# A change to a kernel

A Trainium2 kernel in raw Bass. Each change is traced through the code before it is run; then its result is given, and at the end why.

## The inputs

From the reference program:

~~~python
D_MODEL = 1024
BATCH = 1
SEQ = 512
DEPTH = 2
N_MIXERS = 2
N_A_LAYERS = (DEPTH + N_MIXERS - 1) // N_MIXERS
N_B_LAYERS = DEPTH // N_MIXERS
SSM_EXPAND = 2
D_INNER = SSM_EXPAND * D_MODEL
HEAD_DIM = 64
N_HEADS = D_INNER // HEAD_DIM
N_GROUPS = 4
HEADS_PER_GROUP = N_HEADS // N_GROUPS
D_STATE = 128
SSM_CONV = 4
CONV_DIM = D_INNER + 2 * N_GROUPS * D_STATE
D_IN_PROJ = 2 * D_INNER + 2 * N_GROUPS * D_STATE + N_HEADS
CHUNK = 128
DT_MIN = 0.001
DT_MAX = 0.1
CONV_KERNEL = 31
D_FF = -(-8 * D_MODEL // (3 * 256)) * 256
EPS = 1e-5
DEPTH_2 = 1
A_Q_HEADS = 8
A_KV_HEADS = 2
A_GROUP = A_Q_HEADS // A_KV_HEADS
WINDOW = 128
BLOCK = 128
B_HEADS = 4
B_VDIM = 2 * HEAD_DIM
A_WIDTH = A_Q_HEADS * HEAD_DIM
B_WIDTH = B_HEADS * B_VDIM
D_FF_2 = 256 * ((8 * D_MODEL // 3 + 255) // 256)
ROPE_THETA = 10000.0
EPS_2 = 1e-6
N_MOD = 9
NEG = -1e30
IN_COLS = sum(SPLIT_SIZES)
SPLIT_POINTS = tuple(int(v) for v in np.cumsum(SPLIT_SIZES)[:-1])
_drawn_inputs = setup_inputs
def setup_inputs(seed=0):
    out = dict(first_inputs(seed))
    for name, value in second_inputs(seed + 1).items():
        if name != "x":
            out[name + "_2"] = value
    return out
def setup_inputs(seed=0):
    import zlib
    import numpy as np
    out = dict(_drawn_inputs(seed))
    spreads = {}
    factors = {'cv_norm': 2.712,
     'cv_b_pw1': 6.397,
     'cv_dw_b': 3.545,
     'cv_ln_b': 6.996,
     'cv_b_pw2': 4.243,
     'b_mod_2': 3.29,
     'norm_ffn1_2': 8.0,
     'norm_mix_2': 8.0,
     'qn_a_2': 8.0,
     'kn_a_2': 22.417,
     'sink_a_2': 8.0,
     'qn_b_2': 8.0,
     'kn_b_2': 8.0,
     'lam_q1_2': 64.0,
     'lam_k1_2': 64.0,
     'lam_q2_2': 8.0,
     'lam_k2_2': 8.0,
     'subln_b_2': 64.0,
     'norm_ffn2_2': 24.181}
    for name, (base, spread) in spreads.items():
        noise = np.random.default_rng([zlib.crc32(name.encode()), seed]).standard_normal(out[name].shape)
        drawn = base * np.exp(spread * noise) if base else spread * noise
        out[name] = __import__('jax').numpy.asarray(drawn.astype(out[name].dtype))
    for name, factor in factors.items():
        out[name] = (out[name] * factor).astype(out[name].dtype)
    return out
~~~

## The kernel

This version passes the check below. Parts that the changes do not touch are left out, as marked.

~~~python
from contextlib import ExitStack
import numpy as np
import concourse.bass as bass
from concourse import mybir
F32 = mybir.dt.float32
F32R = mybir.dt.float32r
I32 = mybir.dt.int32
ACT = mybir.ActivationFunctionType
ALU = mybir.AluOpType
AX = mybir.AxisListType
MUL, ADD, SUB, MAX, MIN = ALU.mult, ALU.add, ALU.subtract, ALU.max, ALU.min
P = 128
T = 512
# ... lines 14 to 18 left out
NX = 16
K = 31
# ... lines 21 to 148 left out
    def at(self, *key):
        if self.known is None:
            return None, 0
        name, n = self.known[key]
        return self.sems[name], n
# ... lines 154 to 171 left out
    def wait_ge(self, sem, value):
        if value > 0 and value > self.passed.get(id(sem), 0):
            self.passed[id(sem)] = value
            self.e.wait_ge(sem, value)
def build(nc, dram, steps):
    at, noted = steps.at, steps.noted
    stream = []
    with ExitStack() as ctx:
# ... lines 180 to 184 left out
        XH = sb("XH", [P, NX, T], F32R)
        XL = sb("XL", [P, NX, T], F32R)
# ... lines 187 to 202 left out
        s_pe, s_act, s_dve, s_pool = sem("s_pe"), sem("s_act"), sem("s_dve"), sem("s_pool")
# ... lines 204 to 213 left out
        tmp = [tmpm[:, i, :] for i in range(4)]
# ... lines 215 to 224 left out
        def ps(*key):
            return banks[noted("bank", *key)][:, :]
        def cols(a, j):
            return a[:, j:j + 1]
# ... lines 229 to 250 left out
        tokv = alloc(3 * P).rearrange("p (k c n) -> p k c n", k=3, c=4)
        eT = alloc(P).rearrange("p (c n) -> p c n", c=4)
        smallv = alloc(8)
        sel_f = alloc(32)
        place[0] = 0
        ff_t = [alloc(T) for _ in range(4)]
        mod_ring = [alloc(P * NT) for _ in range(3)]
        silu_t = alloc(P * NT)
        crow = arena[:, NA - P * NT:NA]
        place[0] = 0
        W = K - 1 + T + 2
        xp = [alloc(W) for _ in range(NT)]
        cv = [alloc(T) for _ in range(NT)]
        cgl = [alloc(T) for _ in range(3)]
# ... lines 265 to 270 stand in the diff
        ka, va = alloc(T), alloc(T)
        qkb = [[alloc(T) for _ in range(3)] for _ in range(2)]
        sa = [alloc(T) for _ in range(NT)]
        aT = alloc(4 * T)
        tx = [alloc(T) for _ in range(3)]
        gb = tx[0:2] + qa + qkb[0][0:2]
        eB = [alloc(T) for _ in range(2)]
        eA = [alloc(3 * P), acc0, tmp[3]]
        cs = arena[:, NA - 2 * T:NA].rearrange("p (k n) -> p k n", k=2)
        cos, sin = cs[:, 0, :], cs[:, 1, :]
        mixc = arena[:, NA - 2 * T - NM:NA - 2 * T]
        assert place[0] <= NA - 2 * T - NM
        blk, rot, maskA = mixc[:, 0:2], mixc[:, 2:130], vec[:, 0:384]
# ... lines 284 to 293 left out
        for hd in range(4):
            DST |= {(n, hd): qkb[hd % 2][i] for i, n in enumerate("qkv")}
        hcw, hcb, lam = der[:, 0:96], der[:, 96:120], der[:, 120:124]
        hb, hg, hlb = der[:, 0:8], der[:, 8:16], der[:, 16:24]
# ... lines 298 to 329 left out
        SQ = {x: k for k, x in enumerate(SQ_LIST)}
# ... lines 331 to 360 left out
        def pe_program(e):
# ... lines 362 to 389 left out
            def linear(keys, tiles, slots, ready, of, between=None, eager=False):
                bs = [bank(k, o) for k, o in zip(keys, of if isinstance(of, list) else [of] * len(keys))]
                for i, x in enumerate(slots):
                    if between:
                        between(i)
                    if eager and i == 0:
                        first = [weights(t[0]) for t in tiles]
                        w.wait_ge(*at("xhi", *ready(0)[1:]))
                        for b, (wh, wl, c, ends) in zip(bs, first):
                            e.matmul(b, wl, XH[:, x, :], start=True, stop=False)
                            e.matmul(b, wh, XH[:, x, :], start=False, stop=False)
                        w.wait_ge(*at(*ready(0)))
                        for b, (wh, wl, c, ends) in zip(bs, first):
                            p = e.matmul(b, wh, XL[:, x, :], start=False, stop=False)
                            if ends:
                                p.then_inc(*did(("used", c)))
                        continue
                    for key, b, t in zip(keys, bs, tiles):
                        wh, wl, c, ends = weights(t[i])
                        w.wait_ge(*at(*ready(i)))
                        e.matmul(b, wh, XH[:, x, :], start=i == 0, stop=False)
                        e.matmul(b, wh, XL[:, x, :], start=False, stop=False)
                        p = e.matmul(b, wl, XH[:, x, :], start=False, stop=i == len(slots) - 1)
                        marks = [("used", c)] if ends else []
                        if i == len(slots) - 1:
                            marks.append(("sum", *key))
                            steps.note(("chunk", *key), c)
                        if marks:
                            p.then_inc(*did(*marks))
# ... lines 419 to 427 left out
            def sum_of(s, of, second=False):
# ... lines 429 to 436 left out
                token_sums(b, tmp[3], one, False, True).then_inc(*did(("sum", s, "f")))
                if second:
                    w.wait_ge(*at("sq2", s, 7))
                    token_sums(b2, tmp[1], one, False, True).then_inc(*did(("sum", s, "f2")))
# ... lines 441 to 559 left out
            def ffn(n):
                gate, up, down = ffn_tiles(n)
# ... lines 562 to 569 left out
                linear([("gate", n, 0), ("up", n, 0), ("gate", n, 1), ("up", n, 1)], [gate(0), up(0), gate(1), up(1)], X8,
# ... lines 571 to 579 left out
                def back(g, of=ANY):
                    js = GROUPS[g]
                    for m in range(NT):
                        linear([("down", n, g, m)], [[down(j, m) for j in js]], [8 + 4 * (g % 2) + i for i in range(len(js))],
                               lambda i: ("x", "a", n, js[i]), of)
                for g, js in enumerate(GROUPS):
                    for j in js:
                        if j >= 2:
                            linear([("gate", n, j)], [gate(j)], X8, x_at, ANY)
                            linear([("up", n, j)], [up(j)], X8, x_at, ANY)
# ... lines 590 to 605 left out
            def conformer():
# ... lines 607 to 610 left out
                halves = (slice(0, 64), slice(64, 128))
                def taps(i, k0, k1):
                    if k0 == 0:
                        a = {3: 0, 4: 2, 5: 4, 6: 0, 7: 2}[i]
                        tap_banks[i] = bank(("tap", i, 0), (a,)), bank(("tap", i, 1), (a + 1,))
                    a0 = by_pe.index(i) * W
                    w.wait_ge(*at("xp_lo", i))
                    for k in range(k0, k1, 2):
                        wh, wl, c, ends = weights(("taps", 0, i, k))
                        last = k == TAPS[i] - 2
                        for n, (d, x) in enumerate(((wh, fh), (wh, fl), (wl, fh))):
                            for r, b in zip(halves, tap_banks[i]):
                                p = e.matmul(b, d[r, :], x[r, a0 + k + 1:a0 + k + 1 + T], start=k + n == 0, stop=last and n == 2)
                        if ends or last:
                            p.then_inc(*did(*([("used", c)] if ends else []), *([("sum", "tap", i)] if last else [])))
                CB, XB = (0, 1, 2, 3, 4), (5, 6, 7)
                tap_banks = {}
                linear([("pw", 0, 8), ("pw", 0, 0), ("pw", 0, 9), ("pw", 0, 1)], [pw1(8), pw1(0), pw1(9), pw1(1)], X8, x_at,
# ... lines 629 to 632 left out
                for i in range(2, NT):
                    linear([("pw", 0, 8 + i)], [pw1(8 + i)], X8, x_at, CB)
                    linear([("pw", 0, i)], [pw1(i)], X8, x_at, XB if i < IN_PSUM else CB)
                def mean_of_first(i):
                    w.wait_ge(*at("cv", i))
                    p = token_sums(mean0, cv[i], one, i == LN_ORDER[0], i == LN_ORDER[3])
                    if i == LN_ORDER[3]:
                        p.then_inc(*did(("sum", "mean", 0)))
                def mean_of(i):
                    w.wait_ge(*at("cen", i))
                    p = token_sums(mean, cv[i], one, i == LN_ORDER[4], i == LN_ORDER[7])
                    if i == LN_ORDER[7]:
                        p.then_inc(*did(("sum", "mean", 1)))
                def squares_of(i):
                    w.wait_ge(*at("csq", i))
                    token_sums(var, tmp[LN_ORDER.index(i) % 4], one, i == LN_ORDER[0], i == LN_ORDER[7]).then_inc(
# ... lines 649 to 653 left out
                for k, i in enumerate((0, 1, 3, 4)):
# ... lines 655 to 663 left out
                for k, i in enumerate((0, 1, 3, 4)):
# ... lines 665 to 669 left out
                    mean_of(i)
                    squares_of(i)
                w.wait_ge(*at("mean", 1))
                spread(("mw", 1), small("mean", 1), (0,))
                w.wait_ge(*at("var"))
                bank(("t", 0), (1,))
                bank(("t", 1), (7,))
                spread(("vw", 0), small("var"), (2,))
                def y_at(i):
                    return "x", "cv", i
                def pw2(m):
                    return column("cv_w_pw2", 0, m)
                B2 = (3, 4, 5, 6)
# ... lines 683 to 689 stand in the diff
                def x_at(i):
                    return "x", "n1", i
                sum_of("s5", ANY)
                w.wait_ge(*at("rstd", "s5"))
                spread(("s5", "w"), small("s5"), ANY)
                w.wait_ge(s_mix, 32)
                def tiles(n, i):
                    c = {"ka": 4, "va": 5, "q": 6, "k": 10, "v": 14, "ga": 18, "gb": 26}
                    return two(i) if n == "qa" else column("w_in_2", 0, c[n] + i)
                linear([("ka", 0), ("va", 0), ("qa", 0), ("qa", 1)],
                       [tiles("ka", 0), tiles("va", 0), tiles("qa", 0), tiles("qa", 1)], X8, x_at, ANY)
                def turning(n, i):
                    b = bank(("rot", n, i), ANY)
                    w.wait_ge(*at("xs", n, i))
                    e.matmul(b, rot, X_AT[n, i], start=True, stop=True).then_inc(*did(("sum", "rot", n, i)))
                for what, n, i in mixer_order():
                    if what == "l" and n == "ba":
                        linear([("ba", i)], [[("w_branch_a_2", 0, ((64 * k, 64), (64 * (k + 4), 64)), ((i * P, P),))
                                              for k in range(4)]], [8, 9, 10, 11], lambda k: ("x", "oa", k), ANY)
                    elif what == "l":
                        linear([(n, i)], [tiles(n, i)], X8, x_at, ANY)
                    elif what in ("k1", "q1"):
                        b = bank(("tf", n, i), ANY)
                        w.wait_ge(*at("sqr", n, i))
                        token_sums(b, tmp[SQ[n, i] % 2], blk, True, True).then_inc(*did(("sum", "tf", n, i)))
# ... lines 715 to 724 left out
                    elif what == "sA":
                        hd, qb = n, i
                        t, half = hd % 4, slice(64 * (hd // 4), 64 * (hd // 4) + 64)
# ... lines 728 to 751 left out
                    elif what == "sB":
# ... lines 753 to 756 left out
                        for t in range(2):
                            half = slice(64 * t, 64 * t + 64)
# ... lines 759 to 778 left out
                for m in range(NT):
                    linear([("bb", m)], [[wt("w_branch_b_2", 0, k, m) for k in range(4)]], [12, 13, 14, 15],
                           lambda k: ("x", "ob", k), ANY)
                bank(("acc", "s6"), ANY)
                for m in range(NT):
                    linear([("wo", m)], [column("w_out_2", 0, m)], X8, lambda i: ("x", "m", i), ANY)
# ... lines 785 to 791 left out
        def act_program(e):
# ... lines 793 to 796 left out
            def round_weights(*key, ahead=AHEAD):
                while rounded[0] <= min(noted("chunk", *key) + ahead, CHUNKS - 1):
                    c = rounded[0]
                    rounded[0] += 1
                    if hi_on_act(c):
# ... lines 802 to 804 left out
                        A(WH[:, c % NSPL, :], raw[:, c % NRAW, :], ACT.Copy).then_inc(*did(("hi", c)))
            def sum_squares(s, m):
                v, gain, j = SUMS[s]
                w.wait_ge(*h_at(v, m))
                if gain:
                    if m == 0 and BEFORE[s]:
                        w.wait_ge(*at(*BEFORE[s]))
                    A(XH[:, m, :], h[:, m, :], ACT.Copy, scale=V(gain, j + m)).then_inc(*did(("xhi", s, m)))
                if m == 0:
                    A(ps("acc", s) if s != "s0" else acc0, h[:, m, :], ACT.Square).then_inc(*did(("sq", s, m)))
                else:
                    if m > 2:
                        w.wait_ge(*at("acc", s, m - 2))
                    A(tmp[2 + m % 2], h[:, m, :], ACT.Square).then_inc(*did(("sq", s, m)))
                if s == "s4":
# ... lines 820 to 822 left out
                    A(ps("acc2", s) if m == 0 else tmp[m % 2], h[:, m, :], ACT.Square, scale=g).then_inc(*did(("sq2", s, m)))
            def root(key, out, of, eps, scale):
                w.wait_ge(*at("sum", *of))
                A(out, ps(*of)[:, 0:out.shape[1]], ACT.Sqrt, bias=eps_col(eps), scale=scale).then_inc(*did(("sd", *key), ("free", *of)))
            def widen(out, of, key):
                w.wait_ge(*at("sum", *of))
                A(out, ps(*of), ACT.Copy).then_inc(*did(key, ("free", *of)))
            def sqrt_table():
                A(junk, eps_col(EPS), ACT.Sqrt)
            def mamba():
                w.wait_ge(*at("junk"))
                A(junk, junkm[:, 1:2], ACT.Sqrt)
                for m in range(NT):
                    if m == 0:
                        w.wait_ge(s_first, 16)
                        A(WH[:, 0, 0:T], raw[:, 0, 0:T], ACT.Copy).then_inc(*did(("hi", 0, "half")))
                        w.wait_ge(s_gain, 16)
                    elif m == 1:
                        w.wait_ge(s_raw[0], 16)
                        A(WH[:, 0, T:CT * P], raw[:, 0, T:CT * P], ACT.Copy).then_inc(*did(("hi", 0)))
                    elif m % 2 == 0:
                        c = m // 2
                        w.wait_ge(s_raw[c % NRAW], 16 * (c // NRAW + 1))
                        A(WH[:, c, :], raw[:, c % NRAW, :], ACT.Copy).then_inc(*did(("hi", c)))
# ... lines 847 to 862 left out
                def conv(m, n):
# ... lines 864 to 868 left out
                    A(acc, ps("u", m), ACT.Identity, bias=cols(hcb, m), scale=cols(hcw, 72 + m)).then_inc(*did(("ca", m)))
                    due.append((m, acc))
                def gate():
                    while due:
                        m, acc = due.pop()
                        w.wait_ge(*at("cd", m))
                        A(ps("u", m), acc, ACT.Tanh).then_inc(*did(("ct", m)))
                done = 0
                def head(n):
# ... lines 878 to 887 left out
                    A(D, D, ACT.Exp, scale=-1.0).then_inc(*did(("eD", n)))
# ... lines 889 to 896 left out
                for steps.now, (what, g, i) in placed(0, mamba_order()):
# ... lines 898 to 905 left out
                    elif what == "z":
# ... lines 907 to 909 left out
                        A(ps("z", m), zs[i], ACT.Tanh, scale=0.5).then_inc(*did(("zt", m)))
                    elif what == "o":
                        round_weights("o", g, i)
                    elif what == "dt":
                        w.wait_ge(*at("acs"))
                        A(dt_s, acs, ACT.Exp, bias=acs[:, P - 1:P], scale=-1.0).then_inc(*did(("eacs",)))
# ... lines 916 to 918 left out
                    elif what == "dec":
                        w.wait_ge(*at("sum", "dec", 0))
                        A(tokv.rearrange("p k c n -> p (k c n)"), ps("dec", 0)[:, 0:3 * P], ACT.Copy).then_inc(
# ... lines 922 to 924 left out
                    elif what == "A":
# ... lines 926 to 928 left out
                        A(Btok, ps("Bt", g)[:, 0:3 * P], ACT.Copy).then_inc(*did(("Bt", g), ("free", "Bt", g)))
                    elif what == "D":
# ... lines 931 to 933 left out
                        A(Ist[:, 0, :], ps("S", g, 0), ACT.Copy).then_inc(*did(("I", g, 0), ("free", "S", g, 0)))
# ... lines 935 to 946 left out
                    elif what == "I":
                        if g >= 2:
                            w.wait_ge(*at("sum", "o", g - 2, 7))
                        for j in range(4):
                            w.wait_ge(*at("gn", g, j))
                            A(XH[:, 8 + 4 * par + j, :], zs[j], ACT.Copy).then_inc(*did(("xhi", "g", 4 * g + j)))
# ... lines 953 to 958 left out
            def ffn(n):
# ... lines 960 to 964 left out
                if n < 2:
# ... lines 966 to 971 left out
                    if n == 0:
                        w.wait_ge(s_c, 16)
                        A(silu_t, crow, ACT.Tanh, scale=0.5).then_inc(*did(("c_t",)))
# ... lines 975 to 977 left out
                def pair(g, i, j):
                    t = ff_t[j % 4]
                    w.wait_ge(*(at("fy", n, j) if n < 2 else at("sum", "gate", n, j)))
                    if j >= 4:
                        w.wait_ge(*at("fa", n, j - 4))
                    A(t, ps("gate", n, j), ACT.Tanh, scale=0.5).then_inc(*did(("ft", n, j)))
# ... lines 984 to 986 left out
                    A(XH[:, 8 + 4 * (g % 2) + i, :], ps("up", n, j), ACT.Copy).then_inc(*did(("xhi", "a", n, j)))
# ... lines 988 to 998 left out
                for g, js in enumerate(GROUPS):
                    late = []
                    for i, j in enumerate(js):
# ... lines 1002 to 1024 left out
            def final_norm():
                w.wait_ge(*at("sum", "s4", "f"))
                v1, v = small("s4")[:, 0:4], small("s4b")[:, 0:4]
                A(v1, ps("s4", "f")[:, 0:4], ACT.Sqrt, bias=eps_col(EPS), scale=1.0 / (P * NT)).then_inc(*did(("sd", "s4")))
                w.wait_ge(*at("s4v"))
                A(v, v, ACT.Sqrt, bias=cst[:, COFF["eps"] + 2:COFF["eps"] + 3], scale=1.0 / (P * NT)).then_inc(*did(("sd", "s4b")))
                spread_rows(2, ("s4", "w2"))
                widen(rs[0], ("s4", "w"), ("r", "s4"))
            def spread_rows(n, of):
                o = {1: 24, 2: 0, 3: 48}[n]
                bias = modv[:, o:o + 8]
                w.wait_ge(*at("mods", o // NT))
                for j in range(NT):
                    w.wait_ge(*at("nrm", n, j))
                    A(XH[:, j, :], tmp[j % 2], ACT.Identity, bias=cols(bias, j)).then_inc(*did(("xhi", f"n{n}", j)))
# ... lines 1040 to 1053 left out
            def conformer():
# ... lines 1055 to 1058 left out
                def square(i):
# ... lines 1060 to 1063 left out
                    A(tmp[k % 4], cv[i], ACT.Square).then_inc(*did(("csq", i)))
                for i in range(NT):
# ... lines 1066 to 1069 left out
                    A(g, g, ACT.Tanh, bias=cols(hb, i), scale=0.5).then_inc(*did())
                    w.wait_ge(s_act, did.n)
                    A(g, g, ACT.Identity, bias=half_col, scale=0.5).then_inc(*did(("cgt", i)))
                    if TAPS[i]:
# ... lines 1074 to 1076 left out
                        A(fh[:, a0:a0 + K - 1 + T], xp[i][:, 0:K - 1 + T], ACT.Copy).then_inc(*did(("xp_hi", i)))
                        A(cv[i], xp[i][:, K - 1:K - 1 + T], ACT.Identity, bias=V("dw_b", i),
                          scale=V("dw_w", 8 * (K - 1) + i)).then_inc(*did(("cv0", i)))
# ... lines 1080 to 1082 left out
                w.wait_ge(*at("varv"))
                v = small("var")[:, 0:4]
                A(v, v, ACT.Sqrt, bias=eps_col(EPS), scale=1.0 / (P * NT)).then_inc(*did(("sd", "var")))
                A(junk, eps_col(EPS), ACT.Tanh)
                round_weights("p2", 0, ahead=0)
                def gate(i):
                    w.wait_ge(*at("cn", i))
                    if i >= 2:
                        w.wait_ge(*at("cy", i - 2))
                    A(ps("t", i % 2), cv[i], ACT.Tanh, bias=cols(hlb, i), scale=cols(hg, i)).then_inc(*did(("cyt", i)))
                def linear_part(i):
                    A(tmp[i % 4], cv[i], ACT.Identity, bias=cols(hlb, i), scale=cols(hg, i)).then_inc(*did(("zi", i)))
                def high(i):
# ... lines 1096 to 1103 stand in the diff
                    if i + 1 < NT:
                        gate(i + 1)
                    high(i)
                    if i + 1 < NT:
                        linear_part(i + 1)
                sqrt_table()
                for m in range(NT):
                    round_weights("p2", m)
                    sum_squares("s3", m)
            def mixer():
                root(("s5",), small("s5")[:, 0:4], ("s5", "f"), EPS2, 1.0 / (P * NT))
                spread_rows(1, ("s5", "w"))
                w.wait_ge(s_mix, 32)
# ... lines 1117 to 1119 left out
                def copy_in(n, i, scale=None):
# ... lines 1121 to 1125 left out
                    out = A(X_AT[n, i], ps(n, i), ACT.Copy, **({} if scale is None else {"scale": scale}))
                    out.then_inc(*did(("xs", n, i), *((("free", n, i),) if n in ("v", "va") else ())))
                def squares_in(n, i):
# ... lines 1129 to 1131 left out
                    A(tmp[k % 2], ps(n, i), ACT.Square).then_inc(*did(("sqr", n, i)))
                for steps.now, (what, n, i) in placed(5, mixer_order()):
                    if what == "l":
                        round_weights(n, i)
                        if n in ("ga", "gb"):
# ... lines 1137 to 1149 left out
                            A(dst, ps(n, i), ACT.Tanh, scale=0.5).then_inc(*did(("gt", n, i), ("free", n, i)))
# ... lines 1151 to 1157 left out
                    elif what == "v1":
# ... lines 1159 to 1161 left out
                        A(DST[n, i], ps("vt", n, i), ACT.Copy).then_inc(*did(("y", n, i), ("free", "vt", n, i)))
                    elif what == "sA":
# ... lines 1164 to 1168 left out
                        A(eA[u % 3][:, 0:m], eA[u % 3][:, 0:m], ACT.Exp, bias=v[:, 1:2], scale=f, accum_out=v[:, 2:3])
                        A(v[:, 3:4], V("sink", hd), ACT.Exp, bias=v[:, 1:2]).then_inc(*did(("xA", hd, qb)))
                    elif what == "vA":
# ... lines 1172 to 1177 left out
                        A(rs[u % 2][:, 0:m], ps("vA", hd, qb)[:, 0:m], ACT.Copy).then_inc(*did(("pT", hd, qb), ("free", "vA", hd, qb)))
                    elif what == "oA":
                        w.wait_ge(*at("pA", n + 4, 3))
                        w.wait_ge(*at("sum", "down", 2, len(GROUPS) - 1, NT - 1))
                        A(XH[:, 8 + n, :], ps("OA", n), ACT.Copy).then_inc(*did(("xhi", "oa", n)))
                    elif what == "sB":
# ... lines 1184 to 1186 left out
                        for t in range(2):
# ... lines 1188 to 1191 left out
                            A(eB[t], ps("sB", hd, qb, t), ACT.Exp, bias=v[:, t:t + 1], scale=f[:, t:t + 1],
                              accum_out=v[:, 2 + t:3 + t]).then_inc(*did(("xB", hd, qb, t), ("free", "sB", hd, qb, t)))
                    elif what == "tB":
# ... lines 1195 to 1198 left out
                        A(aT.rearrange("p (k q) -> p k q", k=4)[:, :, qb * P:(qb + 1) * P], blocks4(ps("tB", hd, qb)),
                          ACT.Copy).then_inc(*did(("aT", hd, qb), ("free", "tB", hd, qb)))
                    elif what == "pB":
# ... lines 1202 to 1204 left out
                        A(tmp[2], ps("OB", n), ACT.Copy)
# ... lines 1206 to 1209 left out
                    elif what == "mB":
                        w.wait_ge(*at("on", n))
                        A(XH[:, 12 + n, :], tmp[2], ACT.Copy).then_inc(*did(("xhi", "ob", n)))
                for m in range(NT):
# ... lines 1214 to 1217 left out
                    A(XH[:, m, :], sa[m], ACT.Copy).then_inc(*did(("xhi", "m", m)))
# ... lines 1219 to 1230 left out
        def dve_program(e):
            w = Waits(e)
            did = steps.counter("dve")
            TT, TS = e.tensor_tensor, e.tensor_scalar
            def STT(out, a, s, b, op0, op1):
                return e.scalar_tensor_tensor(out=out, in0=a, scalar=s, in1=b, op0=op0, op1=op1)
            def own():
                w.wait_ge(s_dve, did.n)
            def low(slot, src, key, hi=None, free=()):
                w.wait_ge(*at("xhi", *key))
                TT(XL[:, slot, :], src, XH[:, slot, :].bitcast(F32), SUB).then_inc(*did(("x", *key), *free))
            def sum_squares(s, m):
                v, gain, j = SUMS[s]
                if gain:
                    w.wait_ge(*at("xhi", s, m))
                    w.wait_ge(*h_at(v, m))
                    STT(XL[:, m, :], h[:, m, :], V(gain, j + m), XH[:, m, :].bitcast(F32), MUL, SUB).then_inc(*did(("x", s, m)))
                if 1 <= m < NT - 1:
# ... lines 1249 to 1252 left out
                    if s == "s0":
                        TT(acc0, acc0, tmp[2 + m % 2], ADD).then_inc(*did(("acc", s, m)))
                    else:
# ... lines 1256 to 1258 left out
                        TT(acc0 if last else a, a, tmp[2 + m % 2], ADD).then_inc(
                            *did(("acc", s, m), *((("free", "acc", s),) if last else ())))
                    if s == "s4":
# ... lines 1262 to 1265 left out
                        TT(rs[1] if last else b, b, tmp[m % 2], ADD).then_inc(
# ... lines 1267 to 1277 left out
            def add_h(v, m, key, scale=None, bias=None):
# ... lines 1279 to 1283 left out
                if bias is not None:
                    STT(h[:, m, :], ps(*key), bias, h[:, m, :], ADD, ADD).then_inc(*marks)
                elif scale is not None:
                    STT(h[:, m, :], ps(*key), scale, h[:, m, :], MUL, ADD).then_inc(*marks)
                else:
                    TT(h[:, m, :], h[:, m, :], ps(*key), ADD).then_inc(*marks)
            def mamba():
# ... lines 1291 to 1295 left out
                for m in range(NT):
                    if m == 0:
                        w.wait_ge(*at("hi", 0, "half"))
                        TT(WL[:, 0, 0:T], raw[:, 0, 0:T], WH[:, 0, 0:T].bitcast(F32), SUB).then_inc(*did(("split", 0, "half")))
                        w.wait_ge(s_gain, 16)
                    elif m == 1:
                        w.wait_ge(*at("hi", 0))
                        TT(WL[:, 0, T:CT * P], raw[:, 0, T:CT * P], WH[:, 0, T:CT * P].bitcast(F32), SUB).then_inc(*did(("split", 0)))
                    elif m % 2 == 0:
                        c = m // 2
                        w.wait_ge(*at("hi", c))
                        TT(WL[:, c, :], raw[:, c % NRAW, :], WH[:, c, :].bitcast(F32), SUB).then_inc(*did(("split", c)))
# ... lines 1308 to 1311 left out
                TS(hcb, Vs("conv_b", 0, 24), 0.5, None, MUL).then_inc(*did(("half",)))
# ... lines 1313 to 1320 left out
                TS(dt_v, dt_v, V("dt_bias"), None, ADD).then_inc(*did())
                own()
                STT(dt_u, dt_v, -1.0, dt_v, MUL, MIN).then_inc(*did(("dec_u",)))
                def decays():
                    w.wait_ge(*at("exp_u"))
                    TS(dt_s, dt_u, 2.0, None, ADD).then_inc(*did())
# ... lines 1327 to 1333 left out
                    TS(dt_q, dt_s2, 1.0 / 17, None, MUL).then_inc(*did())
                    for k in (15, 13, 11, 9, 7, 5, 3):
                        own()
                        STT(dt_q, dt_q, 1.0 / k, dt_s2, ADD, MUL).then_inc(*did())
                    own()
                    STT(dt_q, dt_q, 1.0, dt_s, ADD, MUL).then_inc(*did())
                    TS(dt_dt, dt_v, 0.0, None, MAX).then_inc(*did())
                    own()
                    STT(dt_dt, dt_q, 2.0, dt_dt, MUL, ADD).then_inc(*did())
                    w.wait_ge(*at("exp_a"))
                    TS(smallv[:, 1:2], smallv[:, 0:1], -1.0, None, MUL).then_inc(*did())
                    own()
                    TS(dt_v, dt_dt, smallv[:, 1:2], None, MUL).then_inc(*did())
# ... lines 1347 to 1349 left out
                    TS(dt_dg, ident, acs[:, P - 1:P], None, MUL).then_inc(*did(("dg",)))
# ... lines 1351 to 1363 left out
                def gates():
                    if due["u"]:
# ... lines 1366 to 1375 left out
                        STT(dst, ps("u", m), 1.0, tmp[n % 2], ADD, MUL).then_inc(*did(("uv", m), ("free", "u", m)))
# ... lines 1377 to 1461 left out
                            TT(Ist[:, c, :], Ist[:, c, :], ps("S", g, c), ADD).then_inc(*did(("I", g, c), ("free", "S", g, c)))
# ... lines 1463 to 1494 left out
            def spread_rows(n, of, gain, v):
                o = {1: 24, 2: 0, 3: 48}[n]
                bias = modv[:, o:o + 8]
                w.wait_ge(*at("gain_f"))
                w.wait_ge(*at("sum", *of))
                for j in range(NT + 1):
                    if j < NT:
# ... lines 1502 to 1504 left out
                        STT(tmp[j % 2], h[:, j, :], cols(gain, j), ps(*of), MUL, MUL).then_inc(
                            *did(("nrm", n, j), *((("free", *of),) if j == NT - 1 else ())))
                    if j:
                        i = j - 1
                        w.wait_ge(*at("xhi", f"n{n}", i))
                        STT(XL[:, i, :], tmp[i % 2], cols(bias, i), XH[:, i, :].bitcast(F32), ADD, SUB).then_inc(
# ... lines 1511 to 1520 left out
            def ffn(n):
                if n == 0:
                    w.wait_ge(*at("c_t"))
                    STT(crow, silu_t, 1.0, crow, ADD, MUL).then_inc(*did())
                    own()
                    TS(crow, crow, 0.5, None, MUL).then_inc(*did())
# ... lines 1527 to 1538 left out
                def pair(g, i, j):
                    t, y, u = ff_t[j % 4], ps("gate", n, j), ps("up", n, j)
                    steps.now = steps.now[0], 20 * g + i + 1
                    w.wait_ge(*at("sum", "gate", n, j))
# ... lines 1543 to 1545 left out
                    STT(t, t, 1.0, y, ADD, MUL).then_inc(*did(("free", "gate", n, j)))
                    w.wait_ge(*at("sum", "up", n, j))
                    if n < 2:
                        STT(u, u, 0.5, r, MUL, MUL).then_inc(*did())
# ... lines 1550 to 1552 left out
                    else:
                        STT(u, t, 0.5, u, MUL, MUL).then_inc(*did(("fa", n, j)))
# ... lines 1555 to 1565 left out
                scale = None if n < 2 else gains[(None, None, 0, 2)[n]][1]
                def back(g, s=None):
                    last_sums(v0 + g, s, 20 * g + 25, lambda m: ("down", n, g, m),
                              scale=lambda m: None if scale is None else cols(scale, m))
# ... lines 1570 to 1582 left out
            def gains_of():
                for i in range(9):
                    w.wait_ge(*at("mods", i))
                for n, (name, sc, g, half) in enumerate((("norm_ffn1", 1, 2, 0.5), ("norm_mix", 4, 5, 1.0), ("norm_ffn2", 7, 8, 0.5))):
                    a, b = gains[n]
                    STT(a, modv[:, 8 * sc:8 * sc + 8], 1.0, Vs(name, 0, 8), ADD, MUL)
                    TS(b, modv[:, 8 * g:8 * g + 8], half, None, MUL).then_inc(*did(("gains", n)))
                w.wait_ge(*at("gains", 2))
                TT(gain_f, gains[0][0], Vs("final_norm", 0, 8), MUL).then_inc(*did(("gain_f",)))
            def final_norm():
                v1, v2 = small("s4")[:, 0:4], small("s4b")[:, 0:4]
                w.wait_ge(*at("sd", "s4"))
                TS(v2, ps("s4", "f")[:, 0:4], EPS2, None, MUL).then_inc(*did(("free", "s4", "f")))
# ... lines 1596 to 1602 left out
            def stream_normed():
                w.wait_ge(*at("r", "s4"))
                for j in range(NT):
                    STT(h[:, j, :], h[:, j, :], V("final_norm", j), rs[0], MUL, MUL).then_inc(*did(("h", 18, j)))
            def tables(k):
                if k == 1:
# ... lines 1609 to 1611 left out
                    TS(t_pos, t_pos, cst[:, COFF["invf"]:COFF["invf"] + 1], None, MUL).then_inc(*did())
                if k in (1, 2):
# ... lines 1614 to 1618 left out
                    TS(t_n, t_pos, 1.0 / (2 * np.pi), 0.25 * (1 - i), MUL, ADD).then_inc(*did())
                    own()
                    TS(t_n, t_n, big, big, ADD, SUB).then_inc(*did())
                    own()
                    STT(r, t_n, -c1, t_pos, MUL, ADD).then_inc(*did())
                    own()
                    STT(r, t_n, -c2, r, MUL, ADD).then_inc(*did())
                    own()
                    STT(r, t_n, -c3, r, MUL, ADD).then_inc(*did())
                    own()
                    if i == 0:
                        TS(r, r, np.pi / 2, None, ADD).then_inc(*did())
                        own()
                    TS(r, r, 3.1415925, -3.1415925, MIN, MAX).then_inc(*did(("ang", i)))
                if k == 3:
# ... lines 1634 to 1642 left out
                    TT(lam[:, 2:3], lam[:, 0:1], lam[:, 1:2], SUB).then_inc(*did())
                    own()
                    TS(lam[:, 3:4], lam[:, 2:3], 0.8 - 0.6, -1.0, ADD, MUL).then_inc(*did(("lam",)))
            def conformer():
# ... lines 1647 to 1656 left out
                def chain(i):
# ... lines 1658 to 1662 left out
                    else:
                        TS(cv[i], x, V("dw_w", 8 * (K - 1) + i), V("dw_b", i), MUL, ADD).then_inc(*did())
                        n = did.n
                        yield
                    for k in range(TAPS[i], K - 1):
                        w.wait_ge(s_dve, n)
                        late = K - 1 - k
                        d = STT(cv[i][:, late:T], x[:, 0:T - late], V("dw_w", 8 * k + i), cv[i][:, late:T], MUL, ADD)
                        d.then_inc(*did(*((("cv", i), ("free", "pw", 0, i)) if k == K - 2 and i < IN_PSUM else ())))
                        n = did.n
                        yield
                def joined(i):
                    w.wait_ge(*at("cv0", i))
                    own()
                    w.wait_ge(*at("sum", "tap", i))
                    n = did.n
                    rows = (slice(0, 64), slice(64, 128))
                    for half, r in enumerate(rows):
                        TT(cv[i][r, :], ps("tap", i, half)[r, :], cv[i][r, :], ADD).then_inc(*did())
                        yield
                    for half, r in enumerate(rows):
                        w.wait_ge(s_dve, n + 1 + half)
                        TT(cv[i][r, 1:T], ps("tap", i, half)[rows[1 - half], 0:T - 1], cv[i][r, 1:T], ADD).then_inc(
                            *did(("free", "tap", i, half), *((("cv", i),) if half else ())))
# ... lines 1687 to 1700 left out
                for i in range(NT):
# ... lines 1702 to 1710 left out
                    if TAPS[i]:
                        STT(xp[i][:, K - 1:K - 1 + T], y, V("b_pw1", i), g, ADD, MUL).then_inc(
                            *did(("glu", i), ("free", "pw", 0, i)))
                    else:
                        STT(y, y, V("b_pw1", i), g, ADD, MUL).then_inc(*did(("glu", i)))
                    more((0, 7, 9, 1, 1, 1, 1, 1)[i])
                    if TAPS[i]:
# ... lines 1718 to 1720 left out
                        TT(fl[:, a0:a0 + n], xp[i][:, 0:n], fh[:, a0:a0 + n].bitcast(F32), SUB).then_inc(*did(("xp_lo", i)))
                        more(8)
                HALF, N = NT // 2, P * NT
                def centre(i):
                    w.wait_ge(*at("cv", i))
                    TT(cv[i], cv[i], ps("mw", 0), SUB).then_inc(*did(("cen", i), *((("free", "mw", 0),) if i == NT - 1 else ())))
# ... lines 1727 to 1737 left out
                TS(v, ps("mean", 0)[:, 0:4], 1.0 / (P * HALF), None, MUL).then_inc(*did(("mean", 0), ("free", "mean", 0)))
# ... lines 1739 to 1751 left out
                TS(m, ps("mean", 1)[:, 0:4], 1.0 / N, None, MUL).then_inc(*did(("mean", 1), ("free", "mean", 1)))
                own()
                STT(v, m, -float(N), m, MUL, MUL).then_inc(*did())
# ... lines 1755 to 1757 left out
                w.wait_ge(*at("sd", "var"))
                e.reciprocal(v, v).then_inc(*did(("var",)))
                def less_mean(i):
                    w.wait_ge(*at("sum", "mw", 1))
                    w.wait_ge(*at("csq", i))
                    TT(cv[i], cv[i], ps("mw", 1), SUB).then_inc(*did(("cl", i), *((("free", "mw", 1),) if i == NT - 1 else ())))
                def scaled(i):
                    w.wait_ge(*at("sum", "vw", 0))
                    w.wait_ge(*at("cl", i))
                    TT(cv[i], cv[i], ps("vw", 0), MUL).then_inc(*did(("cn", i), *((("free", "vw", 0),) if i == NT - 1 else ())))
                def gated(i):
                    w.wait_ge(*at("cyt", i))
                    w.wait_ge(*at("zi", i))
# ... lines 1771 to 1783 stand in the diff
                        scaled(i + 1)
                    gated(i)
                    if i + 2 < NT:
                        less_mean(i + 2)
                    low(8 + i, cv[i], ("cv", i))
                last_sums(11, "s3", 1000, lambda m: ("p2", m), bias=lambda m: V("b_pw2", m))
            def mixer():
                invert(("s5",), small("s5")[:, 0:4])
                spread_rows(1, ("s5", "w"), gains[1][0], 24)
                w.wait_ge(s_mix, 32)
                w.wait_ge(*at("cs", 0))
                for i, (name, f) in enumerate((("qn_a", 0.125), ("kn_a", 1.0), ("qn_b", 0.125), ("kn_b", 1.0))):
                    TS(gq[:, i:i + 1], V(name), f, None, MUL)
                TS(gs, V("subln"), 1.0 - (0.8 - 0.6), None, MUL).then_inc(*did(("gq",)))
                own()
                def unturned(n, i):
# ... lines 1800 to 1802 left out
                    STT(DST[n, i], ps(n, i), gain_of(n), cos, MUL, MUL).then_inc(*did(("free", n, i)))
# ... lines 1804 to 1815 left out
                def finish(keep=0):
                    while len(late) > keep:
                        what, hd, qb = late.pop(0)
                        if what == "sA":
# ... lines 1820 to 1825 left out
                            TS(ex, ex, v[:, 5:6], None, MUL).then_inc(*did(("pr", hd, qb)))
                        else:
# ... lines 1828 to 1832 left out
                            TS(eB[0], eB[0], v[:, 4:5], None, MUL).then_inc(*did())
                            own()
                            STT(eB[0], eB[1], v[:, 1:2], eB[0], MUL, ADD).then_inc(*did(("eB", hd, qb)))
                for steps.now, (what, n, i) in placed(5, mixer_order()):
                    if what not in ("sA", "sB", "tB", "vA", "pA"):
                        finish()
                    if what == "l" and n in ("ga", "gb"):
                        dst = sa[i] if n == "ga" else gb[i]
                        w.wait_ge(*at("gt", n, i))
                        TS(dst, dst, 0.5, 0.5, MUL, ADD).then_inc(*did(("g", n, i)))
# ... lines 1843 to 1852 left out
                    elif what == "sA":
# ... lines 1854 to 1862 left out
                        e.tensor_tensor_reduce(out=ex, in0=ps("sA", hd, qb)[:, 0:m], in1=maskA[:, m0:m0 + m], scale=1.0,
# ... lines 1864 to 1866 left out
                        TS(v[:, 1:2], v[:, 0:1], f, V("sink", hd), MUL, MAX).then_inc(*did())
                        own()
                        TS(v[:, 1:2], v[:, 1:2], -1.0, None, MUL).then_inc(*did(("mA", hd, qb)))
                        late.append((what, hd, qb))
                        finish(1)
                    elif what == "oA":
                        low(8 + n, ps("OA", n), ("oa", n), free=(("free", "OA", n),))
# ... lines 1874 to 1887 left out
                    elif what == "mB":
                        w.wait_ge(*at("sum", "ow", n))
                        STT(tmp[2], tmp[2], gs, ps("ow", n), MUL, MUL).then_inc(*did(("on", n), ("free", "ow", n)))
                        low(12 + n, tmp[2], ("ob", n))
# ... lines 1892 to 1905 left out
        def pool_program(e):
            w = Waits(e)
            did = steps.counter("pool")
            for c in range(HEAD, CHUNKS):
# ... lines 1910 to 1919 left out
                e.tensor_tensor(lo, x, hi.bitcast(F32), SUB).then_inc(*did(("split", c)))
# ... lines 1921 to 1942 left out
    for t, (name, i, rows, cols) in enumerate(stream):
# ... lines 1944 to 2013 left out
~~~

## The check

Each version is built for the chip and then run in the instruction-level simulator with its race detector on. The run must end, and the outputs must be finite and agree with the reference within bounds. A version can fail by a data race, a semaphore race, a deadlock, NaN or inf, wrong values, a read of memory that it has not written, or a refusal by the build. The simulator fills memory that was never written with NaN and refuses most reads of bytes that still belong to an earlier tile.

## Change 1, to the kernel above

~~~diff
--- before.py
+++ after.py
@@ -265,6 +265,7 @@
         fh, fl = (X[:, 8:16, :].rearrange("p s n -> p (s n)") for X in (XH, XL))
         by_pe = [i for i in range(NT) if TAPS[i]]
         IN_PSUM = 3
+        TOKEN_HALVES = (slice(0, T // 2), slice(T // 2, T))
         LN_ORDER = (0, 1, 3, 4, 5, 2, 6, 7)
         place[0] = 0
         qa = [alloc(T) for _ in range(4)]
@@ -683,7 +684,7 @@
                 def acc_bank(i):
                     if i == NT - 1:
                         bank(("acc", "s3"), (0,))
-                linear([("p2", m) for m in range(4)], [pw2(m) for m in range(4)], list(range(8, 16)), y_at, B2, acc_bank)
+                linear([("p2", m) for m in range(4)], [pw2(m) for m in range(4)], list(range(8, 16)), y_at, B2, acc_bank, eager=True)
                 for m in range(4, NT):
                     linear([("p2", m)], [pw2(m)], list(range(8, 16)), y_at, B2)
             def mixer():
@@ -1096,8 +1097,13 @@
                     w.wait_ge(*at("cy", i))
                     w.wait_ge(*at("sum", "tap", 7))
                     A(XH[:, 8 + i, :], cv[i], ACT.Copy).then_inc(*did(("xhi", "cv", i)))
-                gate(0)
-                high(0)
+                for k, c in enumerate(TOKEN_HALVES):
+                    w.wait_ge(*at("cnh", k))
+                    A(ps("t", 0)[:, c], cv[0][:, c], ACT.Tanh, bias=cols(hlb, 0), scale=cols(hg, 0)).then_inc(*did(("cyth", k)))
+                w.wait_ge(*at("sum", "tap", 7))
+                for k, c in enumerate(TOKEN_HALVES):
+                    w.wait_ge(*at("cyh", k))
+                    A(XH[:, 8, c], cv[0][:, c], ACT.Copy).then_inc(*did(("xhih", k), *((("xhi", "cv", 0),) if k else ())))
                 gate(1)
                 linear_part(1)
                 for i in range(1, NT):
@@ -1771,13 +1777,23 @@
                     STT(cv[i], ps("t", i % 2), 1.0, tmp[i % 4], ADD, MUL).then_inc(
                         *did(("cy", i), *((("free", "t", i % 2),) if i >= NT - 2 else ())))
                 less_mean(0)
-                scaled(0)
+                w.wait_ge(*at("sum", "vw", 0))
                 own()
-                TS(tmp[0], cv[0], cols(hg, 0), cols(hlb, 0), MUL, ADD).then_inc(*did(("zi", 0)))
+                for k, c in enumerate(TOKEN_HALVES):
+                    TT(cv[0][:, c], cv[0][:, c], ps("vw", 0)[:, c], MUL).then_inc(*did(("cnh", k)))
+                for k, c in enumerate(TOKEN_HALVES):
+                    w.wait_ge(*at("cnh", k))
+                    TS(tmp[0][:, c], cv[0][:, c], cols(hg, 0), cols(hlb, 0), MUL, ADD).then_inc(*did(("zih", k)))
+                for k, c in enumerate(TOKEN_HALVES):
+                    w.wait_ge(*at("cyth", k))
+                    w.wait_ge(*at("zih", k))
+                    STT(cv[0][:, c], ps("t", 0)[:, c], 1.0, tmp[0][:, c], ADD, MUL).then_inc(
+                        *did(("cyh", k), *((("cy", 0),) if k else ())))
+                for k, c in enumerate(TOKEN_HALVES):
+                    w.wait_ge(*at("xhih", k))
+                    TT(XL[:, 8, c], cv[0][:, c], XH[:, 8, c].bitcast(F32), SUB).then_inc(*did(*((("x", "cv", 0),) if k else ())))
                 less_mean(1)
-                gated(0)
                 scaled(1)
-                low(8, cv[0], ("cv", 0))
                 less_mean(2)
                 for i in range(1, NT):
                     if i + 1 < NT:
~~~

### Trace

**Step 1. The hunks.**
- Hunk 1 adds `TOKEN_HALVES`, columns 0:256 and 256:512 (T = 512). No allocation.
- Hunk 2 adds `eager=True` to the PE `linear` for ("p2", 0..3): slots 8..15, banks from `B2` = (3, 4, 5, 6), waits through `y_at`.
- Hunk 3 (ACT) replaces `gate(0)` and `high(0)` by two half Tanh writes into `ps("t", 0)` and two half copies into `XH[:, 8, c]`. New keys "cyth", "xhih"; it waits on "cnh", "cyh", ("sum", "tap", 7).
- Hunk 4 (DVE) replaces `scaled(0)`, the `tmp[0]` affine, `gated(0)` and `low(8, ...)` by halves. It touches `cv[0]`, `ps("vw", 0)` (bank 2), `ps("t", 0)` (bank 1), `tmp[0]`, `XL[:, 8]`. New keys "cnh", "zih", "cyh".

**Step 2. Eager path, keys.** With `ready(0)` = ("x", "cv", 0), the path waits `at("xhi", *ready(0)[1:])` = ("xhi", "cv", 0), then ("x", "cv", 0). Are both still noted? ACT marks ("xhi", "cv", 0) on the copy of k = 1; DVE marks ("x", "cv", 0) on the subtract of k = 1. Each wait is a count on that engine's semaphore, and the k = 0 instruction increments the same semaphore, so a count of n + 2 needs both completions. PE therefore reads `XH[:, 8, :]` and `XL[:, 8, :]` whole only after both halves are written.

**Step 3. Eager path, sums.** For i = 0, each of four banks gets `wl·XH` with `start=True`, `wh·XH`, then `wh·XL`: the same three products as the plain path. Four `bank` calls over `B2` give four open groups, as before; the body of `bank` is left out. ("used", c) moves to the `wh·XL` matmul, the last reader of `wh`. The last reader of `wl` is an earlier matmul, and the Trainium skill, TensorE: Matmul & The Clock Gate, states that matmuls start and end in program order. Slots 9..15 run the plain path with `start=i == 0` false; i = 7 stops and marks ("sum", "p2", m). `between(0)` does nothing, since `acc_bank` acts only at i = 7.

**Step 4. Can the eager weight fetch deadlock?** `first = [weights(t[0]) for t in tiles]` takes four tiles before any ("used", c) is signalled. The order of `weights` calls is unchanged: (m0, 0), (m1, 0), (m2, 0), (m3, 0). With `CT * P` larger than T = 512 (`raw[:, 0, T:CT * P]`), a chunk holds more than four tiles, so the four span at most two chunks. A hang would need a ring of one chunk; `WH[:, c, :]` is indexed by c = m // 2 up to 3 for m = 6, so the ring has at least four slots. ACT's `round_weights("p2", 0, ahead=0)` goes up to the chunk noted at i = 7, past the first tiles, and rounds only the chunks for which `hi_on_act(c)` holds. The bodies of `weights` and `hi_on_act` are left out; no printed line forms a cycle.

**Step 5. DVE scaling of cv[0].** The removed `scaled(0)` carried waits on ("sum", "vw", 0) and ("cl", 0). The first is restored. The second is covered by `own()`, which waits for `did.n`, the count after `less_mean(0)`. If that count is n, the halves complete at n + 1 ("cnh", 0) and n + 2 ("cnh", 1), on disjoint columns. One PSUM input each, fp32: legal. ("free", "vw", 0) belongs to i = 7 and stays. ("cn", 0) vanishes; its printed reader was `gate(0)`, also removed.

**Step 6. tmp[0].** The halves write `tmp[0][:, c]` after ("cnh", k), counts n + 3 and n + 4. The earlier PE read of `tmp[0]` in `squares_of` precedes the ("vw", 0) spread on PE, whose sum DVE has waited for. The next writer is ACT's `linear_part(4)`, issued after `high(3)` waited ("cy", 3), a DVE count above both "cyh". ("zi", 0) vanishes with `gated(0)`, its reader.

**Step 7. Write over cv[0] by the gating.** `STT(cv[0][:, c], ...)` overwrites columns read by ACT's Tanh and by DVE's affine. `w.wait_ge(*at("cyth", k))` and `w.wait_ge(*at("zih", k))` order both, half by half. ("cy", 0) sits on k = 1 (n + 6), so `gate(2)` rewrites `ps("t", 0)` after both DVE reads.

**Step 8. Bank 1, two engines.** The ACT sequence is: wait ("cnh", 0); Tanh into `ps("t", 0)[:, 0:256]`, marking ("cyth", 0); wait ("cnh", 1); Tanh into `ps("t", 0)[:, 256:512]`, marking ("cyth", 1). The DVE sequence at k = 0 is: wait ("cyth", 0); wait ("zih", 0); `STT(cv[0][:, 0:256], ps("t", 0)[:, 0:256], ...)`.

Both halves lie in one bank: 512 fp32 columns are 2048 bytes, bytes 0..1023 and 1024..2047, on all 128 partitions. Is ACT's second write ordered against DVE's first read? DVE's read waits for ACT's first Tanh only. ACT's second Tanh waits for ("cnh", 1) = n + 2, while DVE's read completes at n + 5. ACT's first wait on ("cyh", 0) comes after the second Tanh. Neither side waits for the other.

In time, ("cnh", 1) is met early, so the second Tanh starts as the first ends, which is the moment ("cyth", 0) releases DVE. The Trainium skill, PSUM — Partial Sum Buffer, states that two engines on one bank and quadrant at once collide even at disjoint columns, ScalarE write against VectorE read included, and that guarding must go by bank and quadrant, not by address. The old code had one whole Tanh and one whole read behind ("cyt", 0). The split leaves an unordered ACT write and DVE read on bank 1 in all four quadrants: a bank conflict.

**Step 9. XH and XL of slot 8.** The removed `high(0)` carried ("cy", 0) and ("sum", "tap", 7). The tap wait is restored before the copies, protecting `fh`, which aliases `XH[:, 8:16, :]`; ("cyh", k) replaces the other. DVE's `XL[:, 8, c]` write follows ("xhih", k), which follows the tap wait, so PE's reads of `fl` are finished. These are SBUF accesses on disjoint columns, each written before it is read under the same name.

**Step 10. Wait cycle between ACT and DVE.** The chain cnh → cyth → cyh → xhih → x runs forward for both k. `gate(1)` waits ("cn", 1) from `scaled(1)`, which follows DVE's `XL` halves, and those need only "xhih", issued before `gate(1)`. Bank 2 has DVE as its only reader here. The chain has no loop.

**Step 11. Forecast.** Values, keys, operands and SBUF ordering close in steps 2 to 7, 9 and 10; the eager fetch shows no cycle in the printed lines. The one fault found is in step 8: ACT's Tanh into `ps("t", 0)[:, 256:512]` and DVE's read of `ps("t", 0)[:, 0:256]` share bank 1 with no ordering on any schedule. The check counts a PSUM bank conflict as a data race, so the run is expected to stop there.

Verdict before the run: it fails with a data race (chance of passing: 14 in 100).

### Result

The version failed with a data race.

~~~text
PsumBankConflict: PSUM bank conflict (core 0): DVE READ(ps1) and the earlier Activation WRITE(ps1) both use PSUM bank 1, partitions 0-31, and nothing orders them: the earlier instruction is Activation instruction #589 and engine DVE is only synchronized with Activation instructions through #588.
Prior Instruction I-13991 : ACT Activation wait:S[s_dve]>=834 out=[dt.float32@ps1_set+256:[[512, 128], [1, 256]]] in=[dt.float32@arena_set+4608:[[16408, 128], [1, 256]], dt.float32@der_set+16:[[160, 128], [1, 1]], dt.float32@der_set+8:[[160, 128], [1, 1]], 0] func=ActivationFunctionType.Tanh  update:S[s_act]++1
Current Instruction I-17226 : DVE TensorScalarPtr wait:S[s_dve]>=835 out=[dt.float32@arena_set+4352:[[16408, 128], [1, 256]]] in=[dt.float32@ps1_set:[[512, 128], [1, 256]], 1, dt.float32@tmpm_set:[[2048, 128], [1, 256]]] op0=AluOpType.add reverse0=False op1=AluOpType.mult reverse1=False apply_transpose=False is_tensor_scalar_addr=False is_scalar_tensor_tensor=True is_tensor_tensor_scan=False negate_second_output=False  update:S[s_dve]++1
~~~

## Trying a fix

Step 8 found this fault. Activation #589 is the second half Tanh (`ps1_set+256`, wait `s_dve` 834, "cnh" 1). The DVE `STT`, waiting for `s_dve` 835 ("zih" 0), knows Activation only through #588. Bank 7, already held as ("t", 1), separates the halves and keeps their overlap.

~~~diff
--- before.py
+++ after.py
@@ -1100,5 +1100,5 @@
                 for k, c in enumerate(TOKEN_HALVES):
                     w.wait_ge(*at("cnh", k))
-                    A(ps("t", 0)[:, c], cv[0][:, c], ACT.Tanh, bias=cols(hlb, 0), scale=cols(hg, 0)).then_inc(*did(("cyth", k)))
+                    A(ps("t", k)[:, c], cv[0][:, c], ACT.Tanh, bias=cols(hlb, 0), scale=cols(hg, 0)).then_inc(*did(("cyth", k)))
                 w.wait_ge(*at("sum", "tap", 7))
                 for k, c in enumerate(TOKEN_HALVES):
@@ -1788,5 +1788,5 @@
                     w.wait_ge(*at("cyth", k))
                     w.wait_ge(*at("zih", k))
-                    STT(cv[0][:, c], ps("t", 0)[:, c], 1.0, tmp[0][:, c], ADD, MUL).then_inc(
+                    STT(cv[0][:, c], ps("t", k)[:, c], 1.0, tmp[0][:, c], ADD, MUL).then_inc(
                         *did(("cyh", k), *((("cy", 0),) if k else ())))
                 for k, c in enumerate(TOKEN_HALVES):
~~~

Each half's Tanh and read now share a bank only with each other, ordered by "cyth". PE claims both banks before the ("vw", 0) spread that precedes "cnh". `gate(1)` rewrites bank 7 only after ("cn", 1), a later DVE count than both reads; `gate(2)` waits for ("cy", 0). No increment is added. The remaining risk is a fault hidden in the eager weight path, whose `weights` body is left out. Chance of passing: 86 in 100.

The patched version passed the check.

The run bears out that, with the second half in bank 7, the `ps1` conflict is gone in the simulator and no other fault follows, though the patched version was not run on a chip. The patch cures the fault and adds no wait; both halves and `eager=True` stay, so it gives up no part of the change. The two hunks were tested only together. That PE's claim of bank 7 waits for the bank's earlier users rests on the body of `bank`, which is left out. A DVE wait on ("cyth", 1) before its first read would also order the pair; it was not run.

## Why change 1 failed

The deciding rule is in the Trainium skill, PSUM — Partial Sum Buffer: two engines on one bank and quadrant at once collide even at disjoint columns. By the same page, a chip on which the two overlap reports error status 1004, and the colliding read mostly returns wrong data; a write that collides only with a read landed intact. Before the change, `gated(0)` read the bank behind ("cyt", 0), which marked one whole-bank Tanh.

The trace in hindsight. Step 8 decided it. The message's counts agree with the trace's: with n = 832, ("cnh", 1) is n + 2 = 834 and ("zih", 0) is n + 3 = 835. Step 3 rested on the left-out `bank`; step 4 on the left-out `weights`, `hi_on_act` and an inferred chunk size; step 6's link from the PE read of `tmp[0]` partly on left-out lines. The patched version keeps `eager=True` and those lines unchanged, which settles these doubts for the simulator only.

To carry over. When a PSUM tile passed from one engine to another is split into column halves with a semaphore per half, check whether the producer's write of the next half and the consumer's read of the previous half fall in the same bank and quadrant. Disjoint columns do not separate them; a different bank, a different quadrant, or a wait by either engine on the other's access does.
